# A change to a kernel

A Trainium2 kernel in Tile for eight cores. Each change is traced through the code before it is run; then its result is given, and at the end why.

## The inputs

From the reference program:

~~~python
D_MODEL = 1024
BATCH = 1
SEQ = 1024
DEPTH = 1
N_BRANCH = 4
MIX = D_MODEL // 4
ML_HEADS = 4
ML_DH = MIX // ML_HEADS
ML_CHUNK = 64
GLA_HEADS = 4
GLA_DH = MIX // GLA_HEADS
GLA_RANK = 16
GLA_TAU = 16.0
GLA_CHUNK = 16
CONF_WIDTH = 31
SC_WIDTH = 3
FFN_WIDTH = 3
FFN_HIDDEN = ((8 * D_MODEL // 3 + 255) // 256) * 256
EPS = 1e-6
IN_SPLITS = (
    ("ml_q", MIX), ("ml_k", MIX), ("ml_v", MIX), ("ml_o", MIX),
    ("ml_i", ML_HEADS), ("ml_f", ML_HEADS),
    ("gla_q", MIX), ("gla_k", MIX), ("gla_v", MIX), ("gla_r", MIX), ("gla_a", GLA_RANK),
    ("conf", 2 * MIX),
    ("sc", 3 * MIX),
    ("gate", N_BRANCH * D_MODEL),
)
IN_WIDTH = sum(w for _, w in IN_SPLITS)
kernel_name = "hybrid_gated_mlstm_gla_conformer_shortconv_block"
_drawn_inputs = setup_float32
def setup_float32(seed: int = 0) -> dict:
    key = jax.random.key(0)
    keys = list(jax.random.split(key, 40))
    def nrm(shape, scale):
        return jax.random.normal(keys.pop(), shape, jnp.float32) * scale
    L = DEPTH
    D = D_MODEL
    return {
        "x": nrm((BATCH, SEQ, D), 1.0),
        "c": nrm((BATCH, D), 1.0),
        "ada_w": nrm((L, D, 6 * D), 0.5 * D ** -0.5),
        "ada_b": nrm((L, 6 * D), 0.02),
        "tm_pre_g": 1.0 + nrm((L, D), 0.05),
        "tm_post_g": 1.0 + nrm((L, D), 0.05),
        "cm_pre_g": 1.0 + nrm((L, D), 0.05),
        "cm_post_g": 1.0 + nrm((L, D), 0.05),
        "w_in": nrm((L, D, IN_WIDTH), D ** -0.5),
        "ml_i_bias": nrm((L, ML_HEADS), 0.1),
        "ml_f_bias": 3.0 + nrm((L, ML_HEADS), 0.5),
        "ml_norm_g": 1.0 + nrm((L, MIX), 0.05),
        "w_ml_out": nrm((L, MIX, D), MIX ** -0.5),
        "gla_w_a2": nrm((L, GLA_RANK, MIX), GLA_RANK ** -0.5),
        "gla_a_bias": nrm((L, MIX), 0.1),
        "gla_norm_g": 1.0 + nrm((L, MIX), 0.05),
        "w_gla_out": nrm((L, MIX, D), MIX ** -0.5),
        "conf_dw_w": nrm((L, CONF_WIDTH, MIX), CONF_WIDTH ** -0.5),
        "conf_dw_b": nrm((L, MIX), 0.02),
        "conf_ln_g": 1.0 + nrm((L, MIX), 0.05),
        "conf_ln_b": nrm((L, MIX), 0.02),
        "w_conf_out": nrm((L, MIX, D), MIX ** -0.5),
        "conf_out_b": nrm((L, D), 0.02),
        "sc_dw_w": nrm((L, SC_WIDTH, MIX), SC_WIDTH ** -0.5),
        "w_sc_out": nrm((L, MIX, D), MIX ** -0.5),
        "merge_gate_b": nrm((L, N_BRANCH * D), 0.02),
        "w_o": nrm((L, D, D), D ** -0.5),
        "ffn_w_up": nrm((L, D, 2 * FFN_HIDDEN), D ** -0.5),
        "ffn_dw_w": nrm((L, FFN_WIDTH, 2 * FFN_HIDDEN), FFN_WIDTH ** -0.5),
        "ffn_w_down": nrm((L, FFN_HIDDEN, D), FFN_HIDDEN ** -0.5),
    }
def setup_float32(seed=0):
    import zlib
    import numpy as np
    out = dict(_drawn_inputs(seed))
    spreads = {}
    factors = {'tm_post_g': 3.828,
     'cm_pre_g': 2.903,
     'cm_post_g': 3.894,
     'ml_i_bias': 64.0,
     'ml_norm_g': 8.0,
     'gla_a_bias': 8.0,
     'gla_norm_g': 8.0,
     'conf_dw_b': 8.0,
     'conf_ln_g': 8.0,
     'conf_ln_b': 40.845,
     'conf_out_b': 29.215,
     'merge_gate_b': 8.0}
    for name, (base, spread) in spreads.items():
        noise = np.random.default_rng([zlib.crc32(name.encode()), seed]).standard_normal(out[name].shape)
        drawn = base * np.exp(spread * noise) if base else spread * noise
        out[name] = __import__('jax').numpy.asarray(drawn.astype(out[name].dtype))
    for name, factor in factors.items():
        out[name] = (out[name] * factor).astype(out[name].dtype)
    return out
def setup_inputs():
    return {k: jnp.asarray(v).astype(jnp.bfloat16) for k, v in setup_float32(0).items()}
~~~

## The kernel

This version passes the check below. Parts that the changes do not touch are left out, as marked.

~~~python
import numpy as np
import ml_dtypes
import concourse.bass as bass
import concourse.tile as tile
from concourse import mybir
from concourse import replica_groups as rgm
from concourse.libnrt import PhysicalAddress
BF = mybir.dt.bfloat16
F = mybir.dt.float32
I16 = mybir.dt.int16
A = mybir.ActivationFunctionType
O = mybir.AluOpType
X = mybir.AxisListType.X
ds = bass.ds
G8 = [list(range(8))]
EPS = 1e-6
NEG = -1e30
HW = 384
def input_shard_spec():
    return {
        "x": (None, ("core_a", "core_b", "hbm"), None),
        "c": (None, ("core_a", "core_b", "hbm")),
        "ada_w": (None, ("core_a", "core_b", "hbm"), None),
    }
# ... lines 25 to 45 left out
def kernel(tc, ins, outs):
    nc = tc.nc
    V, S, P, T = nc.vector, nc.scalar, nc.gpsimd, nc.tensor
# ... lines 49 to 54 left out
    with tc.sbuf_pool(name="sb", bufs=1) as sb, tc.psum_pool(name="ps", bufs=1) as ps:
        def psum(shape, dt, tag, bufs, name):
            return ps.tile(shape, dt, tag=tag, bufs=bufs, name=name)
        def mm(shape, name, dt=F):
            return psum(shape, dt, "mm", 4, name)
        def sm(shape, name, dt=F):
            return psum(shape, dt, "sm", 4, name)
        def t_(shape, dt, name, **k):
            return sb.tile(shape, dt, name=name, **k)
        live = []
        cap_now = [3.3]
        def ld(out, in_, cost=0.0, q=None, cap=None):
            cap = cap or cap_now[0]
            d = (q or nc.sync).dma_start(out=out, in_=in_)
            if cost:
                tot = 0.0
                for prev, c_ in reversed(live):
                    tot += c_
                    if tot >= cap:
                        tc.add_manual_dep(d.ins, prev.ins.name,
# ... lines 75 to 79 left out
        def v128(name):
            return ins[name][0, :].rearrange("(r c) -> r c", c=128)
# ... lines 82 to 98 left out
        R3 = t_([64, 128], BF, "R3")
        warm_in = t_([128, 512], BF, "warm_in", tag="x1t1")
        R2 = t_([32, 128], BF, "R2")
        ifb = t_([36, 2], BF, "ifb")
# ... lines 103 to 111 left out
        ada_r = t_([128, 4096], BF, "ada_r", tag="w_up_s")
        ident, ones, negm = cb[:, 0, :], cb[:, 1, :], cb[:, 2, :]
        ndexp, ones4, d4 = cf[:, 0:512], cf[:, 512:640], cf[:, 640:644]
        oneh, ngm, nj0 = co[:, 0:8], co[:, 8:16], co[:, 16:24]
        def load_w1(j, cap=None):
            for k in (0, 4):
                ld(w1[j][:, k:k + 4], w_in[:, k:k + 4, ds(offs[j], 128)], 0.75, cap=cap)
        def load_wg(b):
            for k in (0, 4):
                ld(wg[b][:, k:k + 4], w_in[:, k:k + 4, ds(pid * 128 + 3352 + 1024 * b, 128)], 0.75)
        def row(r0, n, src, q=None):
            ld(R3[r0:r0 + n, :], src, q=q)
# ... lines 124 to 155 left out
        def a2a(dst, src, pat="R p S f -> S p R f"):
            with tc.collective(replica_groups=G8, shared_outs=[dst], sems=1) as cc:
                inc = cc.remote_dma_broadcast_einops(dst, src, remote_sem=cc.sems[0], rearrange=pat)
                cc.wait_inc(cc.sems[0], inc, acquire=[dst])
        def ag(dst, src):
            with tc.collective(replica_groups=G8, shared_outs=[dst], sems=1) as cc:
                inc = cc.remote_dma_broadcast_einops(dst, src, remote_sem=cc.sems[0], repeat="R p f -> S p R f")
                cc.wait_inc(cc.sems[0], inc, acquire=[dst])
        ET = mybir.EngineType
        with tc.manual_schedule(engines={ET.PE, ET.Activation, ET.DVE, ET.Pool}):
# ... lines 166 to 189 left out
            def mod_mm(w, n, name):
                pm = sm([128, 32], "pm" + name)
                for i in range(n):
                    T.matmul(pm[:, i:i + 1], w[:, 128 * i:128 * i + 128], cs[:], start=True, stop=True)
                mine = t_([128, n], F, "mm" + name)
                V.tensor_copy(mine[:], pm[:, 0:n])
                ev = t_([128, 8, n], F, "me" + name)
                res = t_([128, n], F, "mr" + name)
                def fin(bias):
                    V.tensor_reduce(out=res[:], in_=ev[:].rearrange("p r i -> p i r"), axis=X, op=O.add)
                    V.tensor_tensor(out=res[:], in0=res[:], in1=bias, op=O.add)
                return res, ev, mine, fin
            px = [mm([128, 4, 128], "px", BF) for _ in range(2)]
            def px_tr(i):
                for k in range(4):
                    T.transpose(px[i][:, k, :], xs[:, 512 * i + 128 * k:512 * i + 128 * k + 128], ident)
            px_tr(0)
            V.tensor_copy(xn[0][:], px[0][:])
            mod_t, ev_t, mine_t, fin_t = mod_mm(ada_t, 16, "t")
            px_tr(1)
            def to_cols(R, n, name):
                v = t_([128, n], F, name)
                pv = sm([128, n], "pv", BF)
                T.transpose(pv[:], R[0:n, :], ident[0:n, 0:n])
                V.tensor_copy(v[:], pv[:])
                return v
# ... lines 216 to 219 left out
            hTo = t_([128, 8, 128], BF, "hTo")
            xn1_i = S.activation(xn[1][:], px[1][:], A.Copy)
            dsts = [hT[:, c].rearrange("p s k t -> p s (k t)") for c in range(4)]
            with tc.collective(replica_groups=G8, shared_outs=[ev_t[:]] + dsts, sems=5) as cc:
# ... lines 224 to 235 left out
            for j, k in ((1, 0), (0, 4), (1, 4)):
                d_ = ld(w1[j][:, k:k + 4], w_in[:, k:k + 4, ds(offs[j], 128)], 0.75, cap=9.0)
                tc.add_manual_dep(d_.ins, (xn1_i if j and k else xs_i).ins.name,
# ... lines 239 to 254 left out
            for k in range(8):
                T.transpose(pxo[:, k, :], x_own[:, 128 * k:128 * k + 128], ident)
            S.activation(xTo[:], pxo[:], A.Copy)
            V.memset(on1[:], 1.0)
            V.memset(cbias[:, 0:1], EPS)
# ... lines 260 to 269 left out
            pvw = sm([128, 68], "pvw", BF)
            T.transpose(pvw[:], R1[:], ident[0:68, 0:68])
            V.tensor_copy(cw[:, 0:6], pvw[:, 0:6])
            V.tensor_scalar(out=cw[:, 6:68], in0=pvw[:, 6:68], scalar1=0.5, scalar2=None, op0=O.mult)
            fin_t(v0[:, 8:24])
            V.scalar_tensor_tensor(out=G1[:], in0=mod_t[:, 8:16], scalar=1.0, in1=v0[:, 0:8], op0=O.add, op1=O.mult)
            for k in range(8):
                if k < 5:
                    V.tensor_scalar(out=hTo[:, k, :], in0=xn[k // 4][:, k % 4, :], scalar1=G1[:, k:k + 1], scalar2=SH1[:, k:k + 1], op0=O.mult, op1=O.add)
                else:
                    S.activation(hTo[:, k, :], xn[1][:, k - 4, :], A.Identity, scale=G1[:, k:k + 1], bias=SH1[:, k:k + 1])
            hv = t_([128, 16], F, "hv")
            dg = t_([128, 68, 128], BF, "dg", tag="bigD")
            def diag(eng, i0):
                eng.tensor_tensor(out=dg[:, i0:i0 + 4, :], in0=ident.unsqueeze(1).to_broadcast([128, 4, 128]),
                                  in1=cw[:, i0:i0 + 4].unsqueeze(2).to_broadcast([128, 4, 128]), op=O.mult)
            for i0 in range(0, 28, 4):
                diag(P, i0)
            def modulate(k):
                o = hT[:, k // 2, :, k % 2, :]
                V.tensor_scalar(out=o, in0=o, scalar1=G1[:, k:k + 1], scalar2=SH1[:, k:k + 1], op0=O.mult, op1=O.add)
# ... lines 291 to 309 left out
            for k in range(8):
                ld(w_o[:, k], ins["w_o"][0, 128 * k:128 * k + 128, :], 0.8)
                if k < 6:
                    g, j = k // 3, k % 3
                    ld(R2[9 * g + 3 * j:9 * g + 3 * j + 3, :], ins["ffn_dw_w"][0, :, :][:, ds((pid * 256 + 128 * j if j < 2 else off2) + 2816 * g, 128)])
            dn_d = ins["ffn_w_down"][0, :, :]
            w_dn = {}
            NS = (8, 8, 6)
            def load_dn(j, tags, after=None):
                n = 8 // len(tags)
                w = [t_([128, n, 1024], BF, f"w_dn{j}{i}", tag=tag) for i, tag in enumerate(tags)]
                for s4 in range(NS[j]):
                    r0 = 256 * s4 + 128 * j if j < 2 else 2048 + 128 * s4
                    d_ = ld(w[s4 // n][:, s4 % n], dn_d[r0:r0 + 128, :], 0.8)
                    if after is not None:
                        tc.add_manual_dep(d_.ins, after.ins.name,
                                          mybir.DependencyInfo(mybir.DependencyClass.Sync, mybir.DependencyReason.DATA), reason="behind the exchange")
                w_dn[j] = (lambda M, s4, cols: w[s4 // n][0:M, s4 % n, cols])
            def proj(w, h, name, k0=0, k1=8, p_=None):
                p_ = p_ or mm([128, 512], name)
                for kt in range(k0, k1):
                    T.matmul(toks(p_), w[:, kt, :], hT[:, kt // 2, 4 * h:4 * h + 4, kt % 2, :], start=kt == 0, stop=kt == 7)
                return p_
            def toks(p_):
                return p_[:].rearrange("p (s t) -> p s t", s=4)
            gs = [t_([128, 2, 8, 64], BF, f"gs{i}") for i in range(4)]
            gr = [t_([128, 2, 8, 64], BF, f"gr{i}") for i in range(4)]
            tsl = [slice(0, 64), slice(64, 128)]
            def gate(b, h, k0=0, k1=8, p_=None):
                p_ = p_ or mm([128, 8, 64], "p2")
                for kt in range(k0, k1):
                    T.matmul(p_[:], wg[b][:, kt, :], hT[:, kt // 2, :, kt % 2, tsl[h]], start=kt == 0, stop=kt == 7)
                return p_
            def gate_fin(b, h, p2):
                S.activation(gs[b][:, h], p2[:], A.Tanh, scale=0.5, bias=hv[:, b:b + 1])
            def gblock(bh, extra=None):
                dst = [gr[b][:, h] for b, h in bh] + ([extra[0][:]] if extra else [])
                with tc.collective(replica_groups=G8, shared_outs=dst, sems=len(dst)) as cc:
                    incs = [cc.remote_dma_broadcast_einops(dst[i], gs[b][:, h], remote_sem=cc.sems[i], rearrange="R p S f -> S p R f") for i, (b, h) in enumerate(bh)]
                    if extra:
                        incs.append(cc.remote_dma_broadcast_einops(dst[-1], extra[1][:], remote_sem=cc.sems[len(bh)], repeat="R p f -> S p R f"))
                    for i in range(len(dst)):
                        cc.wait_inc(cc.sems[i], incs[i], acquire=[dst[i]])
            def a2a_many(pairs):
                with tc.collective(replica_groups=G8, shared_outs=[d[:] for d, _, _ in pairs], sems=len(pairs)) as cc:
                    incs = []
                    for i, (d, s_, kind) in enumerate(pairs):
                        kw = {"rearrange": "R p S f -> S p R f"} if kind else {"repeat": "R p f -> S p R f"}
                        incs.append(cc.remote_dma_broadcast_einops(d[:], s_[:], remote_sem=cc.sems[i], **kw))
                    for i, (d, _, _) in enumerate(pairs):
                        cc.wait_inc(cc.sems[i], incs[i], acquire=[d[:]])
# ... lines 361 to 372 left out
            def ab_step(k0, k1, js=(0, 1)):
                for kt in range(k0, k1):
                    if 0 in js and kt in (2, 3):
                        modulate(kt)
                    for i in [2 * j + h for j in js for h in range(2)]:
                        proj(w1[i // 2], i % 2, "p1", kt, kt + 1, pAB[i])
# ... lines 379 to 388 left out
            sxx = t_([128, 128], F, "sxx")
            S.activation(sxx[:], pxx[:], A.Copy)
            V.tensor_tensor(out=lf, in0=mn, in1=ll, op=O.subtract)
            V.tensor_tensor_scan(bl, ones4[:, 0:128], lf, 0.0, O.mult, O.add)
# ... lines 393 to 398 left out
            V.tensor_copy(sA[:, 0:4, :], toks(pAB[0]))
            S.activation(sA[:, 4:8, :], toks(pAB[1]), A.Copy)
            v1 = t_([128, 48], F, "v1")
            pv1 = sm([128, 32], "pv1", BF)
            T.transpose(pv1[:, 0:16], R3[32:48, :], ident[32:48, 32:48])
            V.tensor_copy(v1[:, 32:48], pv1[:, 0:16])
            V.tensor_scalar(out=hv[:, 0:4], in0=v1[:, 44:48], scalar1=0.5, scalar2=None, op0=O.mult)
# ... lines 406 to 420 left out
            V.tensor_copy(sB[:, 0:4, :], toks(pAB[2]))
            S.activation(sB[:, 4:8, :], toks(pAB[3]), A.Copy)
            a2a_many([(rA, sA, 1), (rB, sB, 1)])
            sc4 = t_([4, 16], F, "sc4")
# ... lines 425 to 431 left out
            pE = sm([128, 4, 128], "pE")
            T.matmul(pE[:], ident, negm.unsqueeze(1).to_broadcast([128, 4, 128]), start=True, stop=False)
            for h in range(4):
                T.matmul(pE[:, h, :], ndexp[:, 128 * h:128 * h + 128], cm, start=False, stop=h == 3)
# ... lines 436 to 439 left out
            bg4 = bg[:].rearrange("p a (i s) -> p a i s", i=4)
            D3 = t_([128, 2, 320], F, "D3", tag="hx")
            o3 = [0, 32, 96, 192]
            zc = t_([128, 4], F, "zc")
            wst = t_([128, 4], F, "wst")
            EkB = t_([128, 2, 320], BF, "EkB")
            def decay(i):
                n = 32 * (i + 1)
                V.tensor_tensor(out=D3[:, :, o3[i]:o3[i] + n], in0=bg[:, :, n - 1:n].to_broadcast([128, 2, n]), in1=bg[:, :, 0:n], op=O.subtract)
# ... lines 449 to 455 left out
            PW = t_([128, 4, 128], BF, "PW")
            for h in range(4):
                S.activation(PW[:, h, :], pE[:, h, :], A.Exp, bias=zc[:, h:h + 1])
            S.activation(sC[:, 0:4, 32:160], toks(p20), A.Copy)
            S.activation(sC[:, 1:5, 0:32], toks(p20)[:, :, 96:128], A.Copy)
            V.tensor_scalar(out=qzm[0:64, :, 0, :], in0=rA[0:64, 0:2, :], scalar1=0.125, scalar2=None, op0=O.mult)
            V.tensor_scalar(out=qzm[64:128, :, 1, :], in0=rA[64:128, 0:2, :], scalar1=0.125, scalar2=None, op0=O.mult)
            p21 = proj(w1[2], 1, "p1")
            pv2 = sm([128, 32], "pv2", BF)
            T.transpose(pv2[:], R3[0:32, :], ident[0:32, 0:32])
            V.tensor_copy(v1[:, 0:32], pv2[:])
            pT = sm([128, 4, 128], "pT", BF)
            for i in range(4):
                T.transpose(pT[:, i, :], rA[:, 2 + i, :], ident)
            ktm = t_([128, 256], BF, "ktm")
            vtg = t_([128, 256], BF, "vtg")
# ... lines 472 to 493 left out
            pg_ = payb[:, 130:258].rearrange("p (a e) -> p a e", a=2)
            S.activation(sC[:, 4:8, 32:160], toks(p21), A.Copy)
            S.activation(sC[:, 5:8, 0:32], toks(p21)[:, 0:3, 96:128], A.Copy)
            p30 = gate(3, 0, 0, 4)
            pSt = sm([128, 2, 130], "pSt")
# ... lines 499 to 503 left out
            for i in range(2):
                T.transpose(pTg[:, i, :], rB[:, 4 + i, :], ident)
            for a in range(2):
                T.transpose(pTg[:, 2 + a, :], kB[:, a, 192:320], ident)
            kdt = t_([128, 2, 128], BF, "kdt")
            V.tensor_copy(kdt[:], pTg[:, 2:4, :])
# ... lines 510 to 515 left out
            V.tensor_copy(pg_[0:64], pSg[0:64, :, 0:64])
            S.activation(pg_[64:128], pSg[64:128, :, 64:128], A.Copy)
            st = t_([128, 8, 140], F, "st", tag="la")
            a2a_many([(rC, sC, 1), (st, pay, 0)])
# ... lines 520 to 550 left out
            colv = t_([128, 8], F, "colv")
            S.activation(colv[:], pS2[:], A.Copy)
            ATm = t_([128, 4, 128], BF, "ATm")
            V.tensor_tensor(out=ATm[:], in0=pQ[:].rearrange("p a b t -> p (a b) t"), in1=PW[:], op=O.mult)
# ... lines 555 to 579 left out
            nI = t_([128, 4, 65], F, "nI")
            S.activation(nI[:], pN[:], A.Copy)
            sw = t_([128, 2, 130], BF, "sw")
            V.tensor_tensor(out=sw[:], in0=rC[:, 4:6, 30:160], in1=rC[:, 6:8, 30:160], op=O.mult)
# ... lines 584 to 589 left out
            scbg = t_([128, 2, 128], BF, "scbg")
            S.activation(scbg[:], pbg[:], A.Copy)
            og = t_([128, 4, 128], BF, "og")
            S.activation(og[:, 0:2], rA[:, 6:8, :], A.Tanh, scale=0.5)
# ... lines 594 to 597 left out
            GM = t_([128, 10, 8], F, "GM")
# ... lines 599 to 607 left out
            L = t_([128, 6, 8], F, "Lw")
# ... lines 609 to 629 left out
            def prods(eng, c0, n, w_, j0, j1):
                nj = j1 - j0
                eng.tensor_tensor(out=prod[:, j0:j1, c0:c0 + 2 * n].rearrange("p j (a e) -> p j a e", a=2),
                                  in0=stb[:, j0:j1, c0:c0 + 2 * n].rearrange("p j (a e) -> p j a e", a=2),
                                  in1=w_[:, :, j0:j1].rearrange("p a j -> p j a").unsqueeze(3).to_broadcast([128, nj, 2, n]), op=O.mult)
# ... lines 635 to 648 left out
            def conv(i):
                for k in range(31):
                    T.matmul(pc[:, i, :], dg[:, 6 + 2 * k + i, :], cu[:, i, 2 + k:130 + k], start=k == 0, stop=k == 30)
            cd = t_([128, 2, 128], BF, "cd")
            conv(0)
            conv(1)
            hx = t_([128, 2, 4, 65], F, "hx")
            fin_r(v0[:, 24:56])
            Gp = t_([128, 8], F, "Gp")
# ... lines 658 to 665 left out
            GX = t_([128, 8, 128], BF, "GX")
            GS = t_([128, 8, 128], BF, "GS")
            P.tensor_tensor(out=GX[:], in0=xTo[:], in1=Gp[:].unsqueeze(2).to_broadcast([128, 8, 128]), op=O.mult)
            us = t_([128, 2, 128], BF, "us")
            V.tensor_tensor(out=us[:], in0=psc[:], in1=scbg[:], op=O.mult)
            V.tensor_tensor(out=hx[:, 0], in0=nI[:], in1=ex3[:, 0].unsqueeze(2).to_broadcast([128, 4, 65]), op=O.mult)
            pC = sm([128, 258], "pC")
            for j in range(8):
                T.matmul(pC[:], ident, prod[:, j, :], start=j == 0, stop=j == 7)
            Cst = t_([128, 258], BF, "Cst")
            S.activation(Cst[:], pC[:], A.Copy)
            for i in range(2):
                S.activation(cd[:, i, :], pc[:, i, :], A.Identity, bias=v1[:, 38 + i:39 + i])
# ... lines 679 to 687 left out
                T.matmul(pO[:, h, :], ATg[:, h, :], vtg[:, 64 * h:64 * h + 64], start=True, stop=False)
                T.matmul(pO[:, h, :], qI[:, a, b, :], Cst[:, 130 + 64 * a:194 + 64 * a], start=False, stop=True)
            pct = sm([128, 2, 128], "pct", BF)
            for i in range(2):
                T.transpose(pct[:, i, :], cd[:, i, :], ident)
            H = t_([128, 8, 64], F, "H")
            hq = t_([128, 8, 64], F, "hq")
            den = t_([128, 2, 4], F, "den")
            hss = t_([128, 2, 8], F, "hss")
            hs2 = t_([128, 8], F, "hs2")
            Hn = t_([128, 8, 64], BF, "Hn")
            uT = t_([128, 4, 128], BF, "uT")
            bst = t_([128, 6], F, "bst")
            bag = t_([128, 4], F, "bag")
            cn = t_([128, 256], BF, "cn")
            cv = t_([128, 2, 128], F, "cv")
            ct2 = t_([128, 2, 128], F, "ct2")
            uc = t_([128, 2, 128], BF, "uc")
            def hpow(sl):
                V.tensor_reduce(out=hss[:, 0, sl], in_=hq[:, sl], axis=X, op=O.add)
                V.tensor_scalar(out=hs2[:, sl], in0=hss[:, 0, sl], scalar1=1.0 / 64, scalar2=EPS, op0=O.mult, op1=O.add)
                P.tensor_tensor(out=hss[:, 1, sl], in0=hs2[:, sl], in1=epsh[:, sl], op=O.pow)
            def hnorm(sl):
                V.tensor_tensor(out=Hn[:, sl], in0=H[:, sl], in1=hss[:, 1, sl].unsqueeze(2).to_broadcast([128, 4, 64]), op=O.mult)
            S.activation(hq[:, 4:8], pO[:], A.Square)
            S.activation(H[:, 4:8], pO[:], A.Copy)
            S.activation(GS[:], Gq[:].unsqueeze(2).to_broadcast([128, 8, 128]), A.Copy)
            V.tensor_tensor(out=hx[:, 1], in0=pX[:], in1=ex3[:, 1].unsqueeze(2).to_broadcast([128, 4, 65]), op=O.mult)
            V.tensor_tensor(out=hx[:, 0], in0=hx[:, 0], in1=hx[:, 1], op=O.add)
            V.bn_stats(bst[:], pct[:].rearrange("p a c -> p (a c)"))
            dn = hx[:, 0, :, 64:65].rearrange("p h o -> p (h o)")
            V.scalar_tensor_tensor(out=den[:, 0], in0=dn, scalar=-1.0, in1=dn, op0=O.mult, op1=O.max)
            V.bn_aggr(bag[:, 0:2], bst[:])
            V.tensor_tensor(out=den[:, 0], in0=den[:, 0], in1=ex3[:, 2], op=O.max)
            V.tensor_scalar(out=bag[:, 2:3], in0=bag[:, 1:2], scalar1=EPS, scalar2=None, op0=O.add)
            P.tensor_tensor(out=bag[:, 3:4], in0=bag[:, 2:3], in1=epsh[:, 0:1], op=O.pow)
            V.reciprocal(den[:, 1], den[:, 0])
            hpow(slice(4, 8))
            V.tensor_tensor(out=H[:, 0:4], in0=hx[:, 0, :, 0:64], in1=den[:, 1].unsqueeze(2).to_broadcast([128, 4, 64]), op=O.mult)
            S.activation(hq[:, 0:4], H[:, 0:4], A.Square)
            V.tensor_scalar(out=cn[:], in0=pct[:].rearrange("p a c -> p (a c)"), scalar1=bag[:, 0:1], scalar2=bag[:, 3:4],
                            op0=O.subtract, op1=O.mult)
            hpow(slice(0, 4))
            gate(1, 0, 3, 8, p10)
            gate_fin(1, 0, p10)
            p00 = gate(0, 0)
            pcn = sm([128, 2, 128], "pcn", BF)
            for i in range(2):
                T.transpose(pcn[:, i, :], cn[:, 128 * i:128 * i + 128], ident)
            for i in range(2):
                S.activation(cv[:, i, :], pcn[:, i, :], A.Identity, scale=hv[:, 8 + i:9 + i], bias=hv[:, 10 + i:11 + i])
            S.activation(ct2[:], cv[:], A.Tanh)
            gate_fin(0, 0, p00)
            def branch_t(b, w, u, t, pool=mm):
                py = pool([128, 8, 64], "py")
                for kt in range(8):
                    for i in range(2):
                        T.matmul(py[:, kt, :], w[:, i, 128 * kt:128 * kt + 128], u[:, i, t], start=i == 0, stop=(i == 1 and b != 2))
                    if b == 2:
                        T.matmul(py[:, kt, :], cob[:, 128 * kt:128 * kt + 128], ones[:, 0:64], start=False, stop=True)
                return py
            def gated_t(b, py, h):
                return V.scalar_tensor_tensor(out=mg[b][:, :, tsl[h]], in0=gr[b][:, h], scalar=0.0 if b < 2 and h else 1.0, in1=py[:], op0=O.add, op1=O.mult)
            y3 = branch_t(3, w_sc, us, tsl[0])
            p21 = gate(2, 1, 0, 4)
            V.tensor_tensor(out=og[:, 2:4], in0=og[:, 2:4], in1=rB[:, 6:8, :], op=O.mult)
            hnorm(slice(4, 8))
            gated_t(3, y3, 0)
            hnorm(slice(0, 4))
            V.scalar_tensor_tensor(out=uc[:], in0=ct2[:], scalar=1.0, in1=cv[:], op0=O.add, op1=O.mult)
            def add_t(a, b, h):
                V.tensor_tensor(out=mg[a][:, :, tsl[h]], in0=mg[a][:, :, tsl[h]], in1=mg[b][:, :, tsl[h]], op=O.add)
            pu = sm([128, 4, 128], "pu", BF)
            for c in (1, 0):
                for i in (2 * c, 2 * c + 1):
                    T.transpose(pu[:, i, :], Hn[:, 2 * i:2 * i + 2, :].rearrange("p a b -> p (a b)"), ident)
            for c in (1, 0):
                V.tensor_tensor(out=uT[:, 2 * c:2 * c + 2], in0=pu[:, 2 * c:2 * c + 2], in1=og[:, 2 * c:2 * c + 2], op=O.mult)
            bc = [128, 8, 64]
            GB = [t_([128, 8, 64], BF, f"GB{i}", tag=("D1", "PW", "ATm")[i]) for i in range(3)]
            for i, g_ in enumerate((Gp[:], G2[:], SH2)):
                S.activation(GB[i][:], g_.unsqueeze(2).to_broadcast(bc), A.Copy)
            mgd = mg[0]
            w_ = ((w_ml, uT[:, 0:2]), (w_gla, uT[:, 2:4]), (w_conf, uc))
            def branch(b, h, pool=mm):
                return branch_t(b, w_[b][0], w_[b][1], tsl[h], pool)
            def merge(ys, h):
                gated_t(2, ys[0], h)
                last = gated_t(1, ys[1], h)
                add_t(2, 3, h)
                gated_t(0, ys[2], h)
                add_t(1, 2, h)
                add_t(0, 1, h)
                return last
            yA = [branch(2, 0), branch(1, 0), branch(0, 0, sm)]
            gate(2, 1, 4, 8, p21)
            gate_fin(2, 1, p21)
            gblock([(2, 0), (1, 0), (0, 0), (2, 1)])
            merge(yA, 0)
            p11 = gate(1, 1, 0, 4)
            keep(S.preload_act_table_set("natural_log_exp_and_others"))
            x1h = t_([128, 8, 130], BF, "x1h", tag="prod")
            h2a_ = t_([128, 2, 2, 8, 4, 64], BF, "h2a", tag="bigD")
            h2a = [h2a_[:, i] for i in range(2)]
            h2 = [[t_([128, 4, 64], BF, f"h2{h}{c}", tag=("EqA", "EkA")[c]) for c in range(2)] for h in range(2)]
            ysq = t_([128, 2, 8, 64], BF, "ysq", tag="hq")
            wx = t_([128, 2, 8, 64], BF, "wx", tag="sA")
            wy = t_([128, 2, 8, 64], BF, "wy", tag="sB")
            wr = t_([128, 2, 8, 64], BF, "wr", tag="x_own")
            x1g = t_([128, 2, 8, 64], BF, "x1g", tag="sC")
            rst = t_([128, 4, 2, 64], F, "rst")
            qd = t_([128, 2, 64], F, "qd")
            def w_o_part(p3, h, d0):
                for i in range(p3.shape[1]):
                    for kt in range(8):
                        T.matmul(p3[:, i, :], w_o[:, kt, 128 * (d0 + i):128 * (d0 + i) + 128], mgd[:, kt, tsl[h]], start=kt == 0, stop=kt == 7)
            def rstd(src, i, scale, bias):
                S.activation(rst[:, i, 0, :], src, A.Ln, scale=scale, bias=cbias[:, 0:1])
                if bias is None:
                    S.activation(rst[:, i, 1, :], rst[:, i, 0, :], A.Exp, scale=-0.5)
                else:
                    S.activation(rst[:, i, 1, :], rst[:, i, 0, :], A.Exp, scale=-0.5, bias=bias)
                return rst[:, i, 1, :]
            def rows_(r_, n=8):
                return r_.unsqueeze(1).to_broadcast([128, n, 64])
            def post_sq(h, p3):
                sls, n = [], 0
                for p_ in p3:
                    sls.append((p_, slice(n, n + p_.shape[1])))
                    n += p_.shape[1]
                for p_, sl in sls:
                    S.activation(ysq[:, h, sl], p_[:], A.Square)
                    V.tensor_tensor(out=wx[:, h, sl], in0=p_[:], in1=GX[:, sl, tsl[h]], op=O.mult)
                for p_, sl in sls:
                    V.tensor_tensor(out=wy[:, h, sl], in0=p_[:], in1=GB[0][:, sl], op=O.mult)
            def post(h):
                py_ = (sm if h else mm)([128, 64], "py_")
                pq = sm([128, 2, 64], "pq")
                pw_, pc_ = pq[:, 0, :], pq[:, 1, :]
                for p_, st_, sq in ((py_[:], ones, ysq), (pw_, None, ysq), (pc_, ones, wx)):
                    for k in range(8):
                        T.matmul(p_, GS[:, k, :] if st_ is None else st_, sq[:, h, k, :], start=k == 0, stop=k == 7)
                r1 = rstd(py_[:], h, 0.25 / 1024, cbias[:, 1:2])
                yield
                P.tensor_tensor(out=wr[:, h], in0=wy[:, h], in1=rows_(r1), op=O.mult)
                def ge1(b, p_):
                    S.activation(ge[:], p_[:], A.Exp, scale=-1.0, bias=hv[:, 12 + b:13 + b])
                    S.activation(ge[:], ge[:], A.Ln, bias=1.0)
                def ge2(b):
                    S.activation(gs[b][:, 1], ge[:], A.Exp, scale=-1.0, bias=cbias[:, 2:3])
                if h == 0:
                    ge1(1, p11)
                q = qd[:, h]
                V.tensor_tensor(out=q, in0=pw_, in1=r1, op=O.mult)
                V.scalar_tensor_tensor(out=q, in0=pc_, scalar=2.0, in1=q, op0=O.mult, op1=O.add)
                V.tensor_tensor(out=q, in0=q, in1=r1, op=O.mult)
                V.tensor_tensor(out=q, in0=q, in1=sxx[:, tsl[h]], op=O.add)
                V.tensor_scalar(out=q, in0=q, scalar1=0.0, scalar2=None, op0=O.max)
                r2 = rstd(q, 2 + h, 1.0 / 1024, None)
                if h == 0:
                    ge2(1)
                    ge1(0, p01)
                    ge2(0)
                V.tensor_tensor(out=x1h[:, :, tsl[h]], in0=wr[:, h], in1=xTo[:, :, tsl[h]], op=O.add)
                V.tensor_tensor(out=x1g[:, h], in0=x1h[:, :, tsl[h]], in1=GB[1][:], op=O.mult)
                for c in range(2):
                    ks = slice(4 * c, 4 * c + 4)
                    V.tensor_tensor(out=h2[h][c][:], in0=x1g[:, h, ks], in1=rows_(r2, 4), op=O.mult)
                    V.tensor_tensor(out=h2[h][c][:], in0=h2[h][c][:], in1=GB[2][:, ks], op=O.add)
                dst = [h2a[h][:, c].rearrange("p s k t -> p s (k t)") for c in range(2)]
                src = [h2[h][c][:].rearrange("p k t -> p (k t)") for c in range(2)]
                if h == 0:
                    dst += [gr[1][:, 1], gr[0][:, 1]]
                with tc.collective(replica_groups=G8, shared_outs=dst, sems=len(dst)) as cc:
                    incs = [cc.remote_dma_broadcast_einops(dst[c], src[c], remote_sem=cc.sems[c], repeat="R p f -> S p R f") for c in range(2)]
                    if h == 0:
                        for i in range(2):
                            incs.append(cc.remote_dma_broadcast_einops(dst[2 + i], gs[1 - i][:, 1], remote_sem=cc.sems[2 + i], rearrange="R p S f -> S p R f"))
                    for c in range(len(dst)):
                        cc.wait_inc(cc.sems[c], incs[c], acquire=[dst[c]])
            x1t = [t_([66, 1024], BF, f"x1t{h}", tag=("hx", "x1t1")[h]) for h in range(2)]
            def x1_tr(h):
                n, t = (62, slice(2, 64)) if h == 0 else (66, slice(64, 130))
                px1_ = sm([128, 8, 128], "px1", BF)
                for d in range(8):
                    T.transpose(px1_[0:n, d, :], x1h[:, d, t], ident)
                S.activation(x1t[h][0:n, :], px1_[0:n].rearrange("p a b -> p (a b)"), A.Copy)
            p3a = [sm([128, n, 64], "p3") for n in (4, 3, 1)]
            for p_, d0 in zip(p3a, (0, 4, 7)):
                w_o_part(p_, 0, d0)
            post_sq(0, p3a)
            gate(1, 1, 4, 6, p11)
            post0 = post(0)
            next(post0)
            gate(1, 1, 6, 8, p11)
            p01 = gate(0, 1)
            ge = t_([128, 8, 64], F, "ge", tag="H")
            y3 = branch_t(3, w_sc, us, tsl[1])
            yB = [branch(b, 1) for b in (2, 1, 0)]
            for _ in post0:
                pass
            x1_tr(0)
            V.tensor_copy(x1h[:, :, 128:130], x1h[:, :, 0:2])
            gated_t(3, y3, 1)
            behind = merge(yB, 1)
            load_dn(1, ["bigB0"], behind)
            load_dn(0, ["bigA0", "bigA1"], behind)
            v2 = to_cols(R2, 18, "v2")
            def mid_b():
                p3b = [sm([128, 6, 64], "p3b"), sm([128, 2, 64], "p3b")]
                w_o_part(p3b[0], 1, 0)
                w_o_part(p3b[1], 1, 6)
                load_dn(2, ["w_o_s"])
                post_sq(1, p3b)
            U = [[t_([128, 1160], BF, f"U{j}{g}", tag=(f"w1_{j}", f"wg{j}")[g]) for g in range(2)] for j in range(3)]
            for j in range(3):
                for g in range(2):
                    V.memset(U[j][g][:, 0:66], 0.0)
                    V.memset(U[j][g][:, 1090:1092], 0.0)
            sa_tags = (("sA", "sB", "sC"), ("gr2", "gr3", "wg3"))
            ra_tags = (("rA", "rB", "rC"), ("x_own", "hTo", "mg0"))
            NT = (62, 66)
            def up_mm(h, j, between=None):
                M = 128
                pus = [mm([128, 8, 64], "pup") for g in range(2)]
                for i, (c, g) in enumerate(((0, 0), (0, 1), (1, 0), (1, 1)) if j == 0 else ((0, 0), (1, 0), (0, 1), (1, 1))):
                    for kt in range(4 * c, 4 * c + 4):
                        T.matmul(pus[g][0:M], w_up[:, kt, g, 128 * j:128 * j + M], h2a[h][:, c, :, kt % 4, :], start=kt == 0, stop=kt == 7)
                    if between and i == 1:
                        between()
                return pus
            class Conv:
                def __init__(self, h, j, pus):
                    self.h, self.j, self.pus, self.accs, self.w = h, j, pus, [], []
                def drain(self, g):
                    h, j = self.h, self.j
                    u = U[j][g]
                    S.activation(u[:, 66:1090].rearrange("p (s t) -> p s t", s=8)[:, :, tsl[h]], self.pus[g][:], A.Copy)
                    if h == 0:
                        base = u[:, 66:1090].rearrange("p (s t) -> p s t", s=8)
                        w_ = [base[:, :, 2 - k:64 - k] for k in range(3)]
                        nw, n = 8, 62
                    else:
                        w_ = [u[:, 2 - k:1154 - k].rearrange("p (w i) -> p w i", w=9)[:, :, 0:66] for k in range(3)]
                        nw, n = 9, 66
                    acc = t_([128, nw, n], BF, f"acc{h}{j}{g}", tag=f"gs{2 * ((3 * h + j) % 2) + g}")
                    S.activation(acc[:], w_[0], A.Copy, scale=v2[:, 9 * g + 3 * j + 2:9 * g + 3 * j + 3])
                    self.accs.append(acc)
                    self.w.append(w_)
                def taps(self, g):
                    a_, i = self.accs[g][:], 9 * g + 3 * self.j
                    for k in (1, 2):
                        V.scalar_tensor_tensor(out=a_, in0=self.w[g][k], scalar=v2[:, i + 2 - k:i + 3 - k], in1=a_, op0=O.mult, op1=O.add)
                def act(self):
                    return up_act(self.h, self.j, self.accs)
            def up_act(h, j, accs):
                M = 128
                sl_ = t_(accs[0].shape, BF, f"sl{h}{j}", tag=f"gr{(3 * h + j) % 2}")
                sa = t_([128, 8, NT[h]], BF, f"sa{h}{j}", tag=sa_tags[h][j])
                ra = t_([128, 8, NT[h]], BF, f"ra{h}{j}", tag=ra_tags[h][j])
                S.activation(sl_[0:M], accs[0][0:M], A.Silu)
                if h == 0:
                    V.tensor_tensor(out=sa[0:M], in0=sl_[0:M], in1=accs[1][0:M], op=O.mult)
                else:
                    V.tensor_tensor(out=sa[0:M, :, 0:64], in0=sl_[0:M, 1:9, 0:64], in1=accs[1][0:M, 1:9, 0:64], op=O.mult)
                    V.tensor_tensor(out=sa[0:M, :, 64:66], in0=sl_[0:M, 0:8, 64:66], in1=accs[1][0:M, 0:8, 64:66], op=O.mult)
                a2a(ra[:], sa[:])
                return ra
            fsq = t_([128, 8, 66], BF, "fsq", tag="hq")
            ob = [t_([128, 8, NT[h]], BF, f"ob{h}", tag=("EkB", "kB")[h]) for h in range(2)]
            cut_ = ((0, 512, 1024), (0, 256, 512, 768, 1024))
            ot = [[t_([128, 512], BF, f"ot0{c}", tag=("xTo", "D1")[c]) for c in range(2)], t_([128, 1024], BF, "ot1", tag="la")]
            hl = [h_.rearrange("p c s k t -> p (c s k t)") for h_ in h2a]
            wl = w_up[:].rearrange("p k g c -> p (k g c)")
            l0 = hl[0].rearrange("p (s f) -> p s f", s=8)
            land = ((l0[0:62], l0[64:126]),
                    [m_[0:66, 2048 * i:2048 * i + 2048].rearrange("p (s f) -> p s f", s=8) for m_ in (hl[1], wl) for i in range(2)])
            out_r = out[0, :, :].rearrange("(s t) f -> t s f", t=128)
            def gather0(dsts, srcs):
                with tc.collective(replica_groups=G8, shared_outs=dsts, sems=len(dsts), alternate_barrier_sems=True) as cc:
                    for arm in tc.SwitchCoreId([ET.Pool]):
                        me = arm.logical % 8
                        to = rgm.logical_to_physical_core_id(arm.logical - me, arm.node_id_4, trn_type="TRN2")
                        mask = rgm.get_dma_mask_from_physical(arm.pa.phys, to)
                        pa = PhysicalAddress.from_phys(to, node_id=arm.node_id_4)
                        for i in range(len(dsts)):
                            cc.remote_dma(dsts[i][:, me, :], srcs[i], remote_sem=cc.sems[i], pid=pa.pnc, routing_id=pa.rid, dma_engine_mask=mask)
                        if me == 0:
                            inc = 0
                            for r_ in range(8):
                                fr = rgm.logical_to_physical_core_id(arm.logical + r_, arm.node_id_4, trn_type="TRN2")
                                inc += bin(rgm.get_dma_mask_from_physical(fr, to)).count("1")
                            for i in range(len(dsts)):
                                cc.wait_inc(cc.sems[i], inc, acquire=[dsts[i]])
            def down_mm(h, acts, p_, d0, n_d):
                for d in range(d0, d0 + n_d):
                    for j in range(3):
                        M = 128
                        for s in range(NS[j]):
                            T.matmul(p_[:, d - d0, 0:NT[h]], w_dn[j](M, s, slice(128 * d, 128 * d + 128)), acts[j][0:M, s if j < 2 else (0, 2, 3, 4, 6, 7)[s], :],
                                     start=(j == 0 and s == 0), stop=(j == 2 and s == 5))
            rcol = t_([128, 2, 2], F, "rcol")
            def down_sq(h, p_, d0, n_d):
                n, sl = NT[h], slice(d0, d0 + n_d)
                S.activation(fsq[:, sl, 0:n], p_[:, :, 0:n], A.Square)
                V.tensor_tensor(out=ob[h][:, sl], in0=p_[:, :, 0:n], in1=Gc[:, sl].unsqueeze(2).to_broadcast([128, n_d, n]), op=O.mult)
            dps = {}
            def down_tr(h, d0, n_d):
                n = NT[h]
                if h not in dps:
                    dps[h] = ([sm([128, 4, 128], "po", BF) for _ in range(2)], sm([128, 8], "pqf"))
                po, pq = dps[h]
                for k in range(d0, d0 + n_d):
                    T.matmul(pq[0:n, 0:1], fsq[:, k, 0:n], ones[:, 0:1], start=k == 0, stop=k == 7)
                for d in range(d0, d0 + n_d):
                    T.transpose(po[d // 4][0:n, d % 4, :], ob[h][:, d, :], ident)
            def down_fin(h):
                n = NT[h]
                po, pq = dps[h]
                S.activation(rcol[0:n, h, 0:1], pq[0:n, 0:1], A.Ln, scale=1.0 / 1024, bias=cbias[0:n, 0:1])
                S.activation(rcol[0:n, h, 1:2], rcol[0:n, h, 0:1], A.Exp, scale=-0.5)
                hs = [po[c][0:n].rearrange("p a b -> p (a b)") for c in range(2)]
                rc, x1_ = rcol[0:n, h, 1:2], x1t[h][0:n, :]
                if h == 0:
                    V.scalar_tensor_tensor(out=ot[0][0][0:n], in0=hs[0], scalar=rc, in1=x1_[:, 0:512], op0=O.mult, op1=O.add)
                    S.activation(ot[0][1][0:n], hs[1], A.Copy, scale=rc)
                    V.tensor_tensor(out=ot[0][1][0:n], in0=ot[0][1][0:n], in1=x1_[:, 512:1024], op=O.add)
                    gather0(list(land[0]), [o_[0:n] for o_ in ot[0]])
                    for c in range(2):
                        nc.sync.dma_start(out=out_r[2:64, :, 512 * c:512 * c + 512], in_=land[0][c][0:62])
                else:
                    o_ = ot[1][0:n]
                    S.activation(o_[:, 512:1024], hs[1], A.Copy, scale=rc)
                    q4 = [slice(256 * c, 256 * c + 256) for c in range(4)]
                    for c in range(2):
                        V.scalar_tensor_tensor(out=o_[:, q4[c]], in0=hs[0][:, q4[c]], scalar=rc, in1=x1_[:, q4[c]], op0=O.mult, op1=O.add)
                    for c in range(2, 4):
                        V.tensor_tensor(out=o_[:, q4[c]], in0=o_[:, q4[c]], in1=x1_[:, q4[c]], op=O.add)
                    gather0(list(land[1]), [o_[:, c] for c in q4])
                    for c in range(4):
                        nc.sync.dma_start(out=out_r[64:128, :, q4[c]], in_=land[1][c][0:64])
                        nc.scalar.dma_start(out=out_r[0:2, :, q4[c]], in_=land[1][c][64:66])
            cv_ = Conv(0, 0, up_mm(0, 0))
            cv_.drain(0)
            cv_.taps(0)
            cv_.drain(1)
            mid_b()
            post1 = post(1)
            pus01 = up_mm(0, 1, lambda: next(post1))
            for _ in post1:
                pass
            keep(S.preload_act_table_set("silu_and_others"))
            cv_.taps(1)
            acts = [[], []]
            for h, j in ((0, 1), (0, 2), (1, 0), (1, 1), (1, 2)):
                nx = Conv(h, j, up_mm(h, j) if (h, j) != (0, 1) else pus01)
                nx.drain(0)
                acts[cv_.h].append(cv_.act())
                nx.drain(1)
                nx.taps(0)
                nx.taps(1)
                cv_ = nx
                if (h, j) == (1, 1):
                    x1_tr(1)
            acts[1].append(cv_.act())
            actA, actB = acts
            keep(S.preload_act_table_set("natural_log_exp_and_others"))
            pda = [mm([128, 4, 64], "pda") for _ in range(2)]
            for c in range(2):
                down_mm(0, actA, pda[c], 4 * c, 4)
                down_sq(0, pda[c], 4 * c, 4)
            down_tr(0, 0, 4)
            pdb = [mm([128, n, 66], "pdb") for n in (4, 2, 1, 1)]
            down_mm(1, actB, pdb[0], 0, 1)
            down_tr(0, 4, 4)
            down_fin(0)
            down_mm(1, actB, pdb[0][:, 1:4], 1, 3)
            down_sq(1, pdb[0], 0, 4)
            down_mm(1, actB, pdb[1], 4, 2)
            down_sq(1, pdb[1], 4, 2)
            down_tr(1, 0, 4)
            down_mm(1, actB, pdb[2], 6, 1)
            down_sq(1, pdb[2], 6, 1)
            down_tr(1, 4, 2)
            down_mm(1, actB, pdb[3], 7, 1)
            down_sq(1, pdb[3], 7, 1)
            down_tr(1, 6, 1)
            down_tr(1, 7, 1)
            down_fin(1)
~~~

## The check

Each version is built for the chip and then run in the instruction-level simulator with its race detector on. The run must end, and the outputs must be finite and agree with the reference within bounds. A version can fail by a data race, a semaphore race, a deadlock, NaN or inf, wrong values, a read of memory that it has not written, or a refusal by the build. The simulator fills memory that was never written with NaN and refuses most reads of bytes that still belong to an earlier tile. Tile gives a tile its slot at its first write; tiles of one tag take their slots in the order in which the code first writes them, while other ready work may be reordered; a deadlock over slots is found when the kernel is built.

## Change 1, to the kernel above

~~~diff
--- before.py
+++ after.py
@@ -865,13 +865,12 @@
                             incs.append(cc.remote_dma_broadcast_einops(dst[2 + i], gs[1 - i][:, 1], remote_sem=cc.sems[2 + i], rearrange="R p S f -> S p R f"))
                     for c in range(len(dst)):
                         cc.wait_inc(cc.sems[c], incs[c], acquire=[dst[c]])
-            x1t = [t_([66, 1024], BF, f"x1t{h}", tag=("hx", "x1t1")[h]) for h in range(2)]
-            def x1_tr(h):
-                n, t = (62, slice(2, 64)) if h == 0 else (66, slice(64, 130))
+            x1t = [t_([66, 1024], BF, "x1t0", tag="hx")]
+            def x1_tr():
                 px1_ = sm([128, 8, 128], "px1", BF)
                 for d in range(8):
-                    T.transpose(px1_[0:n, d, :], x1h[:, d, t], ident)
-                S.activation(x1t[h][0:n, :], px1_[0:n].rearrange("p a b -> p (a b)"), A.Copy)
+                    T.transpose(px1_[0:62, d, :], x1h[:, d, 2:64], ident)
+                S.activation(x1t[0][0:62, :], px1_[0:62].rearrange("p a b -> p (a b)"), A.Copy)
             p3a = [sm([128, n, 64], "p3") for n in (4, 3, 1)]
             for p_, d0 in zip(p3a, (0, 4, 7)):
                 w_o_part(p_, 0, d0)
@@ -886,7 +885,7 @@
             yB = [branch(b, 1) for b in (2, 1, 0)]
             for _ in post0:
                 pass
-            x1_tr(0)
+            x1_tr()
             V.tensor_copy(x1h[:, :, 128:130], x1h[:, :, 0:2])
             gated_t(3, y3, 1)
             behind = merge(yB, 1)
@@ -1007,7 +1006,7 @@
                 S.activation(rcol[0:n, h, 0:1], pq[0:n, 0:1], A.Ln, scale=1.0 / 1024, bias=cbias[0:n, 0:1])
                 S.activation(rcol[0:n, h, 1:2], rcol[0:n, h, 0:1], A.Exp, scale=-0.5)
                 hs = [po[c][0:n].rearrange("p a b -> p (a b)") for c in range(2)]
-                rc, x1_ = rcol[0:n, h, 1:2], x1t[h][0:n, :]
+                rc, x1_ = rcol[0:n, h, 1:2], x1t[0][0:n, :] if h == 0 else px1b[0:n].rearrange("p a b -> p (a b)")
                 if h == 0:
                     V.scalar_tensor_tensor(out=ot[0][0][0:n], in0=hs[0], scalar=rc, in1=x1_[:, 0:512], op0=O.mult, op1=O.add)
                     S.activation(ot[0][1][0:n], hs[1], A.Copy, scale=rc)
@@ -1047,8 +1046,6 @@
                 nx.taps(0)
                 nx.taps(1)
                 cv_ = nx
-                if (h, j) == (1, 1):
-                    x1_tr(1)
             acts[1].append(cv_.act())
             actA, actB = acts
             keep(S.preload_act_table_set("natural_log_exp_and_others"))
@@ -1072,5 +1069,9 @@
             down_mm(1, actB, pdb[3], 7, 1)
             down_sq(1, pdb[3], 7, 1)
             down_tr(1, 6, 1)
-            down_tr(1, 7, 1)
+            px1b = sm([128, 8, 128], "px1", BF)
+            for d in range(8):
+                if d == 5:
+                    down_tr(1, 7, 1)
+                T.transpose(px1b[0:66, d, :], x1h[:, d, 64:130], ident)
             down_fin(1)
~~~

### Trace

**1. Hunks.**
- a) `x1t` shrinks to one tile, `x1t0`, tag `hx`. The tile on tag `x1t1` is gone. `x1_tr` loses its argument and fixes n = 62 and the slice 2:64.
- b) The call `x1_tr(0)` becomes `x1_tr()`.
- c) In `down_fin`, `x1_` is `x1t[0]` for h == 0 and a view of the PSUM tile `px1b` for h == 1.
- d) The call `x1_tr(1)` after the (1, 1) trip is removed, with its 8 transposes and one ScalarE copy.
- e) At the tail `px1b = sm([128, 8, 128], "px1", BF)` is added. Five transposes come before `down_tr(1, 7, 1)` and three after it.

**2. Hunks a and b.** The old h == 0 path had n = 62 and `slice(2, 64)`, and the new constants are the same. The write `x1t[0][0:62, :]` precedes the read in `down_fin(0)`, where n = NT[0] = 62 and `x1t[0][0:n, :]` reads 62 rows. The tag `x1t1` was also used by `warm_in` earlier; no printed later tile takes it, so losing one user only leaves the slot unclaimed. No other printed line reads `x1t[1]`. These hunks close.

**3. Python binding in hunk c.** `rc, x1_ = rcol[...], x1t[0][0:n, :] if h == 0 else px1b[0:n].rearrange(...)` parses as a pair whose second member is the conditional. In `down_fin(0)` the name `px1b` is not evaluated. It is bound by `px1b = sm(...)` before `down_fin(1)` is called, and the closure sees it. The shape is [66, 8, 128], rearranged to [66, 1024], which the slices `q4` cut into 256-column pieces.

**4. Do the `sm` slots suffice at the tail?** Tag `sm` has 4 bufs. `px1b` is 8 × 128 × 2 = 2048 bytes per partition, exactly one bank. The last users are:
- `dps[0]`: two `po` and one `pqf`, three slots, with their last reads in `down_fin(0)`.
- `dps[1]`: three tiles. `pq` and `po[0]` are first written in `down_tr(1, 0, 4)`, and `po[1]` in `down_tr(1, 4, 2)`.
- `px1b`: first written after `down_tr(1, 6, 1)`.

Before the last set, `down_fin(0)` has already been written into the code, so the three slots of `dps[0]` can be released without waiting on any `down_tr(1, ...)` or on `px1b`. Three tiles of `dps[1]` plus `px1b` make four live tiles in four slots. `px1b` waits for at most one tile of `dps[0]`, whose readers are the Ln activation, the `scalar_tensor_tensor` and the copy of `down_fin(0)`; none of those needs a later transpose. No cycle follows.

**5. The transposes, trips d = 0, 5, 7.** At d = 0 the code has `T.transpose(px1b[0:66, 0, :], x1h[:, 0, 64:130], ident)`: input [128, 66], output [66, 128] in bf16. At d = 5 `down_tr(1, 7, 1)` runs first, which puts a matmul into `pq` and one transpose into `po[1][:, 3, :]`. Then d = 5, 6 and 7 fill the rest. Could the interleaving harm the accumulation in `pq`? The PSUM page of the Trainium skill says that a transpose clears written-bits over its own bank; `px1b` and `po` are in other banks than `pq`, since live tiles hold separate slots. The accumulating chain in `pq` keeps its bits. Runs of 128 elements are even and each starts on a 256-byte boundary, so the pairwise writes of a bf16 transpose land in place.

**6. Is `x1h` still intact that late?** It has tag `prod`, and no printed tile takes that tag after it. Columns 64:128 come from `post(1)` through `V.tensor_tensor(out=x1h[:, :, tsl[h]], ...)`, and columns 128:130 from `V.tensor_copy(x1h[:, :, 128:130], x1h[:, :, 0:2])`. Both come earlier in the code. The removed ScalarE copy took with it its wait on the transposes; the new readers depend on `px1b` directly. Rows 0:66 of `px1b` are written and rows 0:66 are read, so no unwritten bytes are read.

**7. Are the new operands legal in `down_fin(1)`?** `hs = [po[c][0:n]...]` is PSUM, because `po` is an `sm` tile. `x1_` was an SBUF tile for h == 1 and is now PSUM too. Taking the users in order:
- `S.activation(o_[:, 512:1024], hs[1], A.Copy, scale=rc)`: one PSUM input, unaffected.
- Loop c = 0: `V.scalar_tensor_tensor(out=o_[:, 0:256], in0=hs[0][:, 0:256], scalar=rc, in1=x1_[:, 0:256], ...)`. `in0` is PSUM (`po[0]`) and `in1` is PSUM (`px1b`). These are two tensor inputs from PSUM in one VectorE instruction; `scalar=rc` is a pointer scalar in SBUF and does not count.
- Loop c = 1: the same with columns 256:512.
- Loops c = 2 and 3: `V.tensor_tensor(out=o_, in0=o_, in1=x1_[:, q4[c]])` has `in0` in SBUF (`ot1`, tag `la`) and one PSUM input, which is legal.

The PSUM page of the Trainium skill states that a VectorE instruction may take at most one tensor input from PSUM, and that the chip given two reads the second as zeros and raises no error. The c = 0 and c = 1 instructions break that rule on every schedule. In the h == 0 branch the corresponding `in1` is `x1t[0]`, in SBUF, so that branch is within the rule.

**8. Is the pair of PSUM inputs perhaps used elsewhere?** Other printed VectorE lines with a PSUM input pair it with SBUF: `in0=pQ` with `PW`, `in0=p_` with `GX`, `in0=pc_` with `q`, and `in0=psc` with `scbg`. None has two. The rule is therefore newly broken by hunk c.

**9. What does the violation lead to?** If the builder checks operand placement, the instruction is refused before any run. If it does not and the simulator follows the chip, columns 0:512 of rows 64:128 and 0:2 of the output lose the residual x1 and come out finite but wrong. The Trainium skill does not say whether the builder checks it; a rule on what an operand may be is typically checked when the instruction is made.

**10. Weighing.** Slots, order, bindings, source bytes and written-bits all close. The only fault is the two-PSUM-input `scalar_tensor_tensor` in `down_fin(1)`, certain on every schedule and decided by static operand placement. The forecast is a refusal by the build on that instruction; finite wrong values are the second possibility, should nothing check it.

Verdict before the run: the build refuses it (chance of passing: 14 in 100).

### Result

The version was refused by the build.

~~~text
AssertionError: scalar_tensor_tensor: in0 and in1 cannot both be in PSUM; an instruction reads at most one non-scalar input from PSUM (copy one to SBUF first)
~~~

## Trying a fix

Step 7 found this fault: the refused `scalar_tensor_tensor` is the c = 0 one in `down_fin(1)`, with `in0=hs[0][:, q4[c]]` and `in1=x1_[:, q4[c]]` both in PSUM. The repair must move one operand to SBUF; scaling `hs[0]` into `o_` leaves `px1b` read directly.

~~~diff
--- before.py
+++ after.py
@@ -1017,9 +1017,8 @@
                 else:
                     o_ = ot[1][0:n]
+                    S.activation(o_[:, 0:512], hs[0], A.Copy, scale=rc)
                     S.activation(o_[:, 512:1024], hs[1], A.Copy, scale=rc)
                     q4 = [slice(256 * c, 256 * c + 256) for c in range(4)]
-                    for c in range(2):
-                        V.scalar_tensor_tensor(out=o_[:, q4[c]], in0=hs[0][:, q4[c]], scalar=rc, in1=x1_[:, q4[c]], op0=O.mult, op1=O.add)
-                    for c in range(2, 4):
+                    for c in range(4):
                         V.tensor_tensor(out=o_[:, q4[c]], in0=o_[:, q4[c]], in1=x1_[:, q4[c]], op=O.add)
                     gather0(list(land[1]), [o_[:, c] for c in q4])
~~~

Every VectorE add in `down_fin(1)` then has `o_` in SBUF and one PSUM input, as the c = 2 and 3 adds already had. Columns 0:512 gain one bf16 rounding before the add, the same as columns 512:1024. No tile is added, so the four `sm` slots still suffice. The remaining risk is a second fault at the tail that the refusal hid; it seems small. Chance of passing: 90 in 100.

The patched version passed the check.

The run confirms that the patched version builds and passes the check; it was not run on a chip. The patch cures the fault. The c = 0 and c = 1 adds now wait for the new ScalarE copy whose result they read. All four adds still read `px1b` directly, so the change is kept. Given up are the two fused multiply-adds: ScalarE gains a scaled copy of 512 columns, and these are rounded to bf16 once more. No run tested the change's other hunks alone.

## Why change 1 failed

A VectorE instruction may take at most one tensor input from PSUM, by the PSUM page of the Trainium skill, and pointer scalars such as `rc` do not count.

The same `scalar_tensor_tensor` stands in the passing kernel. There `x1_` was `x1t[1]`, an SBUF tile that `x1_tr(1)` filled through a ScalarE copy, so `hs[0]` was its one PSUM tensor input. That copy was the protection, and change 1 removed it.

On a chip. The build refuses this version, so no program exists and nothing reaches a chip.

The trace in hindsight. The forecast was right: the build refused the version. Step 7 decided it, and it correctly cleared c = 2 and 3.

Step 9 is false in "rows 64:128 and 0:2 of the output". `out_r` is `"(s t) f -> t s f"` with t = 128, so those are t positions inside each of the 8 blocks: 66 × 8 = 528 rows of 1024.

Step 9's "typically checked when the instruction is made" was a guess; the message bears it out and settles the doubt between refusal and wrong values. The refusal left steps 4 to 6, on slots, written-bits and `x1h`, untested. The patched version keeps those lines and passed, so no second fault was hidden there from the check.

To carry over. When a change lets a VectorE two-input instruction read a PSUM tile in place of its SBUF copy, look up where the other tensor input lives. Do it for each use separately, since here the `tensor_tensor` uses were legal and the `scalar_tensor_tensor` uses were not.
